# A change to a kernel

A Trainium2 kernel in raw Bass. Each change is traced through the code before it is run; then its result is given, and at the end why.

## The inputs

From the reference program:

~~~python
D_MODEL = 1024
BATCH = 1
SEQ = 512
DEPTH = 1
CONV_WIDTH = D_MODEL
CONV_K = 3
HEAD_DIM = 64
N_Q_HEADS = 8
N_KV_HEADS = 2
GQA_GROUP = N_Q_HEADS // N_KV_HEADS
WINDOW = 128
BLOCK = WINDOW
ROPE_THETA = 10000.0
Q_WIDTH = N_Q_HEADS * HEAD_DIM
KV_WIDTH = N_KV_HEADS * HEAD_DIM
D_FF = 2816
FFN_CONV_K = 3
EPS = 1e-5
IN_SIZES = (CONV_WIDTH, CONV_WIDTH, CONV_WIDTH, Q_WIDTH, KV_WIDTH, KV_WIDTH, D_MODEL, D_MODEL)
IN_WIDTH = sum(IN_SIZES)
IN_SPLITS = tuple(int(c) for c in np.cumsum(IN_SIZES)[:-1])
N_SB_HEADS = 8
N_FOX_HEADS = 8
SB_WIDTH = N_SB_HEADS * HEAD_DIM
FOX_WIDTH = N_FOX_HEADS * HEAD_DIM
MIX_WIDTH = SB_WIDTH + FOX_WIDTH
IN_WIDTH_2 = 3 * SB_WIDTH + 3 * FOX_WIDTH + N_FOX_HEADS
BLOCK_Q = 128
N_MOD = 9
EPS_2 = 1e-6
_drawn_inputs = setup_inputs
def setup_inputs(seed=0):
    out = dict(first_inputs(seed))
    for name, value in second_inputs(seed + 1).items():
        if name != "x":
            out[name + "_2"] = value
    return out
def setup_inputs(seed=0):
    import zlib
    import numpy as np
    out = dict(_drawn_inputs(seed))
    spreads = {}
    factors = {'b_attn_out': 4.341,
     'sinks': 5.548,
     'norm_ffn_w': 3.777,
     'ffn_conv_b': 5.4,
     'b_mod_2': 3.639,
     'g_ffn1_2': 6.342,
     'g_mix_2': 4.565,
     'g_q_2': 8.0,
     'g_k_2': 8.0,
     'g_ffn2_2': 7.942}
    for name, (base, spread) in spreads.items():
        noise = np.random.default_rng([zlib.crc32(name.encode()), seed]).standard_normal(out[name].shape)
        drawn = base * np.exp(spread * noise) if base else spread * noise
        out[name] = jnp.asarray(drawn.astype(out[name].dtype))
    for name, factor in factors.items():
        out[name] = (out[name] * factor).astype(out[name].dtype)
    return out
~~~

## The kernel

This version passes the check below. Parts that the changes do not touch are left out, as marked.

~~~python
from contextlib import ExitStack
import numpy as np
import concourse.bass as bass
from concourse import mybir
from concourse.alu_op_type import AluOpType as ALU
ACT = mybir.ActivationFunctionType
F32 = mybir.dt.float32
F32R = mybir.dt.float32r
I32 = mybir.dt.int32
AX_X = mybir.AxisListType.X
P = 128
SEQ = 512
TB = SEQ // P
D_MODEL = 1024
KC = D_MODEL // P
# ... lines 16 to 18 left out
FF_PARTS = (8, 8, 6)
# ... lines 20 to 38 left out
SLOTS = 4
# ... lines 40 to 55 left out
W_N = 2 * P
# ... lines 57 to 75 left out
UNITS = []
U = {}
def stage_units(name, strips):
    U[name] = len(UNITS)
    UNITS.extend(strips)
# ... lines 81 to 86 left out
def ffn_units(name, a, a0, b, b0, down):
    t0 = 0
    for part, tiles in enumerate(FF_PARTS):
        stage_units((name, "up", part), [s for t in range(t0, t0 + tiles) for s in ((a, a0 + t * P, 0, KC), (b, b0 + t * P, 0, KC))])
        stage_units((name, "down", part), [(down, t * P, t0, tiles) for t in range(KC)])
        t0 += tiles
ffn_units(0, "w_ffn_up", 0, "w_ffn_up", D_FF, "w_ffn_down")
ffn_units(1, "w1_gate_2", 0, "w1_up_2", 0, "w1_down_2")
stage_units("gate_f", [("w_in_2", IN2["ff"] + N_FOX - P, 0, KC)])
stage_units("proj", [("w_in_2", IN2[s] + t * P, 0, KC) for names in (("sq", "sk", "sv"), ("fq", "fk", "fv")) for t in range(4) for s in names])
# ... lines 97 to 103 stand in the diff
FIRST_PAIR = {r: min(q for q in range(N_PAIRS) if PAIRS[q][:2] == r) for r in RUNS}
LAST_PAIR = {r: max(q for q in range(N_PAIRS) if PAIRS[q][:2] == r) for r in RUNS}
# ... lines 106 to 111 stand in the diff
    return sum(v < u and v % 2 == u % 2 for v in PLAIN)
def slot_loads(u):
    return sum(v <= u and v % SLOTS == u % SLOTS for v in PLAIN)
def pair_set(q):
    return (q - FIRST_PAIR[PAIRS[q][:2]]) % 2
# ... lines 117 to 123 left out
def nth_half(q, h):
    if h == 0:
        return 2 * q + (q in FIRST_PAIR.values())
    return 2 * q + (2 if q in LAST_PAIR.values() else 3)
def nth_product(q, n):
    first = FIRST_PAIR[PAIRS[q][:2]]
# ... lines 130 to 136 left out
DOWN_SLOT = {f: U[f, "down", 0] % SLOTS for f in (1, 2)}
assert all(U[f, "down", p] % SLOTS == DOWN_SLOT[f] for f in (1, 2) for p in range(3))
class Entries:
    def __init__(self, f):
        def at(n, half):
            return (DOWN_SLOT[f] + n) % SLOTS * 2 + half
        self.s1, self.s3 = at(1, 0), at(1, 1)
        self.w11, self.w12 = at(0, 0), at(0, 1)
        self.s2, self.s2_raw = at(2, 0), at(2, 1)
# ... lines 146 to 151 stand in the diff
SWAP_AT = {SLOTS: 0} | {SLOTS + n + 1: n for n in range(1, 5)}
THIRD = [U[n] + 2 for n in ((0, "up", 0), (1, "up", 0), "gate_f", (2, "up", 0))]
MOD_AT = {}
for _u in range(U["mix_out"] + 2, U[0, "down", 2]):
    _m = sum(map(len, MOD_AT.values()))
    MOD_AT[_u] = list(range(_m, min(_m + (2 if 0 <= _u - U[0, "down", 0] < KC else 1), MOD_CHUNKS)))
# ... lines 158 to 162 left out
for _f in range(3):
    for _p in range(3):
        Y_FILL[_f, _p] = 16 + _f * FF_TILES + sum(FF_PARTS[:_p])
# ... lines 166 to 186 left out
def f32(t):
    return t.bitcast(F32)
def two_blocks(nc, d, out):
    ctx = ExitStack()
    with ctx:
# ... lines 192 to 195 left out
        st_hi, st_raw, st_lo, st_sum = ([None, None] for _ in range(4))
# ... lines 197 to 207 left out
        w_hi = [sb(f"w_hi{n}", [P, KC, P], F32R) for n in range(SLOTS)]
        with ExitStack() as r0:
            w_raw = [sb(f"w_raw{n}", [P, KC, P], F32, r0) for n in range(SLOTS)]
        with ExitStack() as r0:
            w_lo = [sb(f"w_lo{n}", [P, KC, P], F32R, r0) for n in range(SLOTS)]
# ... lines 213 to 310 left out
        raw_in = [sem(f"raw_in{n}") for n in range(SLOTS)]
        hi_cut, lo_cut, unit_done = sem("hi_cut"), sem("lo_cut"), sem("unit_done")
# ... lines 313 to 364 left out
        def entries(t, first, n=1):
# ... lines 366 to 369 left out
        def vcol(name, k=0):
            return vec[:, VEC[name] + k:VEC[name] + k + 1]
        def bank(b):
# ... lines 373 to 378 stand in the diff
            return w.rearrange("(k p) n -> p k n", p=P)[:, k0:k0 + n_k, c:c + P]
        def tri(banks, j):
            return ps[:, banks[TRI_BANK[j]], TRI_COL[j]:TRI_COL[j] + TRI_N[j]]
# ... lines 382 to 431 left out
                e.dma_start(vec_rows[r:r + n, t, :], flat.rearrange("(r p) -> r p", p=P)).then_inc(vec_landed[t], 16)
        def sync(e):
            x_tok = d["x"][0].rearrange("(t p) n -> p t n", p=P)
# ... lines 435 to 441 stand in the diff
                e.wait_ge(bank_read[u % 2], banks_read(u) + 1)
                for r in range(0, P, 32):
                    e.dma_start(swapped[r:r + 32, n, :], src[r ^ 32:(r ^ 32) + 32, :]).then_inc(swap_landed[n], 16)
# ... lines 445 to 458 left out
            def load_gate(q):
                n = pair_set(q)
                if q - 2 >= FIRST_PAIR[PAIRS[q][:2]] or n == 0 and q > 0:
                    before = q - 2 if q - 2 >= FIRST_PAIR[PAIRS[q][:2]] else q - 1
                    e.wait_ge(blocks_summed, 2 * before + 2)
                    e.wait_ge(strips_summed, 2 * before + 2)
                    e.wait_ge(part_lo, nth_lo(before, "a"))
                    if before == q - 1:
                        e.wait_ge(product_done, nth_product(before, 3))
                name, c, _, _ = UNITS[PAIR_UNIT[q]]
                e.dma_start(entries(st_raw[n], spot(q).w11, 2).rearrange("p (k n) -> p k n", n=P), strip(PAIR_UNIT[q])).then_inc(gate_in[n], 16)
            def load_up_top(q):
                n = pair_set(q)
                if q - 2 >= FIRST_PAIR[PAIRS[q][:2]]:
                    e.wait_ge(product_done, nth_product(q - 2, 7))
                e.dma_start(st_raw[n][:, spot(q).s3, :, :], strip(PAIR_UNIT[q] + 1)[:, 0:KH, :]).then_inc(up_in[n], 16)
            def load_up_bottom(q):
                n = pair_set(q)
                if q - 2 >= FIRST_PAIR[PAIRS[q][:2]]:
                    e.wait_ge(product_done, nth_product(q - 2, 4))
                e.dma_start(st_raw[n][:, spot(q).w22, :, :], strip(PAIR_UNIT[q] + 1)[:, KH:KC, :]).then_inc(up_in[n], 16)
            def load_pairs(run):
                first, last = FIRST_PAIR[run], LAST_PAIR[run]
                if run == RUNS[0]:
                    e.wait_ge(mod_taken, MOD_CHUNKS)
                load_gate(first)
                load_up_top(first)
                load_up_bottom(first)
                e.wait_ge(unit_done, units_before(PAIR_UNIT[first] - 1))
                load_gate(first + 1)
                e.wait_ge(unit_done, units_before(PAIR_UNIT[first]))
                load_up_top(first + 1)
                load_up_bottom(first + 1)
                load_gate(first + 2)
                for q in range(first + 2, last + 1):
                    load_up_top(q)
                    if q < last:
                        load_gate(q + 1)
                    load_up_bottom(q)
            for u in range(SLOTS, N_UNITS):
                for run in RUNS:
                    if u == PAIR_UNIT[FIRST_PAIR[run]]:
                        load_pairs(run)
                if u in IN_PAIR:
                    continue
                slot_before = max(v for v in PLAIN if v < u and v % SLOTS == u % SLOTS)
                e.wait_ge(unit_done, units_before(slot_before) + 1)
                if slot_before < u - SLOTS:
                    q = max(q for q in range(N_PAIRS) if PAIR_UNIT[q] < u) - 1
                    e.wait_ge(blocks_summed, 2 * q + 2)
                    if (u - DOWN_SLOT[PAIRS[q][0]]) % SLOTS < 2:
# ... lines 510 to 512 left out
                if U["w_o"] + SLOTS < u < U["w_o"] + SLOTS + OPEN_STRIPS:
                    e.wait_ge(raw_in[(u - 1) % SLOTS], 16 * slot_loads(u - 1))
# ... lines 515 to 530 left out
        def scalar(e):
            own = [0]
            def after_own(ins):
                ins.then_inc(act_own, 1)
                own[0] += 1
                e.wait_ge(act_own, own[0])
            cut = [0]
            def cut_hi(u):
                if u not in PLAIN or u < cut[0]:
                    return
                assert units_before(u) == units_before(cut[0])
# ... lines 542 to 548 stand in the diff
                    after_own(e.activation(rstd[:, half(h)], total_bank(h), ACT.Ln, bias=EPS_COL[EPS_OF[which]], scale=1.0 / D_MODEL))
                    e.activation(rstd[:, half(h)], rstd[:, half(h)], ACT.Exp, scale=-0.5).then_inc(rstd_set, 1)
            def norm(which, first_unit, groups=0):
# ... lines 552 to 555 left out
                if first_unit:
                    e.wait_ge(unit_done, units_before(first_unit))
# ... lines 558 to 573 left out
            def part_t(f, m):
                e.wait_ge(t_set, 4 * (f - 1) + SUM_ORDER.index(m) + 1)
                if (f, m) == (1, 0):
                    e.wait_ge(mod_turned, sum(MOD_BANKS))
                e.activation(t_hi[:, m, :, :], t_raw[:, m, :, :], ACT.Copy).then_inc(t_hi_set, 1)
            def residual(u0, which=None):
# ... lines 580 to 585 stand in the diff
                        e.wait_ge(bank_read[u % 2], banks_read(u) + 1)
                        e.activation(t_b[c % 2][:, :], x[:, c, :], ACT.Square).then_inc(squared, 1)
                    elif which:
# ... lines 589 to 605 left out
            def first_hi(h, c):
# ... lines 607 to 609 left out
                e.activation(u_hi[:, c, half(h)], half_bank(h, c), ACT.Copy, scale=GAIN["mix"](c)).then_inc(half_hi if h == 0 else u_hi_set, 1)
# ... lines 611 to 624 left out
            for n, c in enumerate(QKV):
                u = U["qkv"] + n
                cut_hi(u + 2)
                e.wait_ge(unit_done, units_before(u) + 1)
# ... lines 629 to 631 left out
                e.activation(dst, ubank(u), ACT.Identity, bias=vcol("b_in", IN1["q"] // P + c)).then_inc(bank_read[u % 2], 1)
                if n < 4:
                    for v in (2 * n, 2 * n + 1):
                        e.wait_ge(x_turned, v + 1)
                        e.activation(x[:, v, :], bank(2 + v % 2), ACT.Copy).then_inc(x_set, 1)
                if n == 2:
                    e.wait_ge(first_in, 16)
                    e.wait_ge(v_turned, 1)
                    e.activation(v1[:, :, :], bank(6).rearrange("p (t n) -> p t n", n=P), ACT.Copy).then_inc(v_set, 1)
# ... lines 641 to 645 left out
            def stage_heads(n, q_src, k_src, v_src):
                e.activation(q_hi2, q_src, ACT.Copy, scale=SCALE).then_inc(q_hi_set, 1)
                e.activation(k_hi2, k_src, ACT.Copy).then_inc(q_hi_set, 1)
                if v_src is not None:
                    stage_values(v_src)
            def stage_values(v_src):
                for h in range(2):
                    cols = slice(HEAD_DIM * h, HEAD_DIM * (h + 1))
                    e.activation(v_hi[:, :, h, cols], v_src(h), ACT.Copy).then_inc(v_hi_set, 1)
# ... lines 655 to 661 left out
            def win_cut(n):
                e.wait_ge(w_turned, n + 1)
                for b, at, w in win_pieces(n):
                    e.activation(w_p_hi[:, at:at + w], ps[:, b, 0:w], ACT.Copy).then_inc(p_hi_set, 1)
            e.wait_ge(row_landed, 32)
            for r in range(4):
                for j in range(2):
                    t = 2 * r + j
                    for s, sec in enumerate(("cc", "cx", "cb", "gc")):
# ... lines 671 to 685 left out
                        if step == 5:
                            for h in range(2):
                                e.wait_ge(w_valued, 2 * r + h + 1)
                                e.activation(q1[own_rows(h), r, :], bank(O_BANKS[h])[own_rows(1 - h)], ACT.Copy).then_inc(w_low, 1)
                        cut_hi(u + 2)
                        if sec == "cc":
                            e.wait_ge(unit_done, units_before(u) + 1)
                            e.wait_ge(y_lo_set, max(0, t - 1))
                            e.activation(t_b[j][:, :], ubank(u), ACT.Identity, bias=vcol("b_in", IN1["cc"] // P + t)).then_inc(bank_read[u % 2], 1)
                        elif sec == "cb":
                            e.wait_ge(bank_read[u % 2], banks_read(u) + 1)
                            e.activation(y_hi[:, t, :], t_b[j][:, :], ACT.Copy).then_inc(y_hi_set, 1)
                        elif sec == "gc":
                            e.wait_ge(unit_done, units_before(u) + 1)
                            e.activation(g_conv[:, t, :], ubank(u), ACT.Sigmoid, bias=vcol("b_in", IN1["gc"] // P + t)).then_inc(bank_read[u % 2], 1)
            for c in range(KC // 2):
# ... lines 702 to 705 left out
                e.activation(o_hi[:, c, :], q1[:, c, :], ACT.Copy).then_inc(o_hi_set, 1)
            for c in range(KC):
                cut_hi(U["conv_out"] + c + 2)
            for t in range(KC):
                u = U["merge"] + 2 * t
                cut_hi(u + 2)
                e.wait_ge(unit_done, units_before(u) + 1)
                if t >= 2:
                    e.wait_ge(y_lo_set, Y_FILL["merge"] + t - 1)
                e.activation(t_b[t % 2][:, :], ubank(u), ACT.Sigmoid, bias=vcol("b_in", IN1["ga"] // P + t)).then_inc(bank_read[u % 2], 1)
                cut_hi(u + 3)
                e.wait_ge(hidden_set, t + 1)
                e.activation(y_hi[:, t, :], t_b[t % 2][:, :], ACT.Copy).then_inc(y_hi_set, 1)
            residual(U["mix_out"], "ffn0")
            def part_gate(q):
                n = pair_set(q)
                e.wait_ge(gate_in[n], 16 * pair_loads(q))
                e.activation(entries(st_hi[n], spot(q).w11, 2), entries(st_raw[n], spot(q).w11, 2), ACT.Copy).then_inc(part_hi, 1)
            def part_sums(q):
                n = pair_set(q)
                e.wait_ge(strips_summed, 2 * q + 1)
                e.wait_ge(strips_summed, 2 * q + 2)
                e.activation(entries(st_hi[n], spot(q).s1, 2), entries(st_raw[n], spot(q).s1, 2), ACT.Copy).then_inc(part_hi, 1)
            def part_second(q):
                n = pair_set(q)
                e.wait_ge(blocks_summed, 2 * q + 1)
                e.activation(entries(st_hi[n], spot(q).s2), entries(st_sum[n], spot(q).s2_raw), ACT.Copy).then_inc(part_hi, 1)
            def part_last(q):
                n = pair_set(q)
                e.wait_ge(blocks_summed, 2 * q + 2)
                e.activation(entries(st_hi[n], spot(q).w22, 2), entries(st_raw[n], spot(q).w22, 2), ACT.Copy).then_inc(part_hi, 1)
            def beside_plain(f, part, t):
                if (f, part) in TOKEN_RUNS and t == 1:
# ... lines 739 to 748 stand in the diff
            def finish(q):
                e.wait_ge(pair_hidden, q + 1)
                e.activation(y_hi[:, PAIRS[q][2], :], pair_tile(q)[:, :], ACT.Copy).then_inc(y_hi_set, 1)
            def keep_sum(q):
# ... lines 753 to 755 left out
                e.activation(t_sb(q), pair_bank(q, 0), ACT.Copy).then_inc(kept, 1)
            def pairs(f, part):
                first, last = FIRST_PAIR[f, part], LAST_PAIR[f, part]
                for q in range(first, last + 1):
                    if q > first:
                        part_sums(q)
                        part_second(q)
# ... lines 763 to 765 left out
                    e.activation(q1_sb, pair_bank(q, 0), ACT.Copy).then_inc(kept, 1)
                    part_last(q)
                    tokens = (f, part) in TOKEN_RUNS and q == first
# ... lines 769 to 790 left out
                    e.activation(q1_sb, pair_bank(q, 2), ACT.Copy).then_inc(kept, 1)
                second_silu(last)
                finish(last)
            def ffn(f, last=None):
                for part, tiles in enumerate(FF_PARTS):
                    u0 = U[f, "up", part]
                    y0 = Y_FILL[f, part]
                    for t in range(PLAIN_TILES[f][part] if f else tiles):
# ... lines 799 to 802 left out
                        e.wait_ge(unit_done, units_before(u) + 1)
                        e.wait_ge(y_lo_set, y0 + t - 1)
                        if f == 0:
                            e.activation(t_a[j][:, 2:2 + SEQ], ubank(u), ACT.Copy).then_inc(bank_read[u % 2], 1)
                            e.wait_ge(hidden_pre, KC + g + 1)
                            e.activation(t_b[j][:, :], t_b[j][:, :], ACT.Silu).then_inc(hidden_act, 1)
                        else:
# ... lines 810 to 812 left out
                            e.activation(t_b[j][:, :], ubank(u), ACT.Silu).then_inc(bank_read[u % 2], 1)
# ... lines 814 to 817 left out
                        e.activation(y_hi[:, t, :], t_b[j][:, :], ACT.Copy).then_inc(y_hi_set, 1)
# ... lines 819 to 836 left out
            def stage_q(q_src, n0):
                e.activation(q_hi2, q_src, ACT.Copy, scale=SCALE).then_inc(st_q_hi, 1)
            def stage_k(k_src):
                e.activation(k_hi2, k_src, ACT.Copy).then_inc(st_q_hi, 1)
            def take_v(i):
                u = p0 + 3 * i + 2
                e.wait_ge(unit_done, units_before(u) + 1)
                if i:
                    e.wait_ge(pv_turned, i)
                e.activation(v_t, ubank(u), ACT.Copy).then_inc(proj_v, 1)
            def stage_v(i):
                u = p0 + 3 * i + 2
                e.wait_ge(pv_turned, i + 1)
                for h in range(2):
                    cols = slice(HEAD_DIM * h, HEAD_DIM * (h + 1))
                    e.activation(v_hi[:, :, h, cols], ubank(u).rearrange("p (t n) -> p t n", n=P)[:, :, cols], ACT.Copy).then_inc(st_v_hi, 1)
# ... lines 853 to 873 left out
            def fox_cut(i, n):
                e.wait_ge(fx_turned, 2 * (i - N_SB) + n + 1)
                for b, at, w in packed(slot_banks(i, n)):
                    e.activation(p_hi[n][:, at:at + w], ps[:, b, 0:w], ACT.Copy).then_inc(pt_hi, 1)
# ... lines 878 to 898 left out
            def take_q(i):
                u = p0 + 3 * i
                e.wait_ge(unit_done, units_before(u) + 1)
                e.activation(fq[:, :], ubank(u), ACT.Copy).then_inc(bank_read[u % 2], 1)
            def take_low(i):
                for n in range(2):
                    e.wait_ge(at_valued, 2 * i + n + 1)
                    e.activation(pair_out(i)[own_rows(n)], value_bank(i, n)[own_rows(1 - n)], ACT.Copy).then_inc(low_out, 1)
            def fill_head(c):
                e.wait_ge(second_out, c + 1)
                e.activation(head_hi(c), pair_out(c), ACT.Copy).then_inc(u_hi_set, 1)
            u = U["gate_f"]
            cut_hi(p0 + 2)
            e.wait_ge(unit_done, units_before(u) + 1)
            stage_q(ubank(p0), 0)
            e.wait_ge(u_lo_set, (FILL["mix2"] + 1) * KC)
            e.wait_ge(unit_done, units_before(u) + 2)
            e.activation(t_b[0][:, :], ubank(u), ACT.Copy).then_inc(bank_read[u % 2], 1)
            e.wait_ge(unit_done, units_before(p0) + 2)
# ... lines 918 to 929 left out
            e.activation(nf[:, :], bank(5), ACT.Copy, scale=-1.0).then_inc(nf_set, 1)
            for i in range(N_SB):
# ... lines 932 to 937 left out
                if i + 1 < N_SB:
                    e.wait_ge(unit_done, units_before(u) + 1)
# ... lines 940 to 945 left out
                if i + 1 < N_SB:
                    e.wait_ge(unit_done, units_before(u) + 2)
# ... lines 948 to 996 left out
            u0 = U[2, "down", 2]
            for c in range(KC + 1):
                if c < KC:
                    cut_hi(u0 + c + 2)
                for h in range(2 if c == KC else 1 if c else 0):
                    cols = half(h) if c == KC else slice(0, SEQ)
                    e.wait_ge(out_turned, c + h)
                    e.activation(out_sb[:, c - 1, cols], bank(out_bank(c - 1, h))[:, cols], ACT.Copy).then_inc(out_copied, 1)
        def vector(e):
            own = [0]
            def after_own(ins):
                ins.then_inc(dve_own, 1)
                own[0] += 1
                e.wait_ge(dve_own, own[0])
            cut = [0]
            def cut_lo(u):
                if u not in PLAIN or u < cut[0]:
                    return
                assert units_before(u) == units_before(cut[0])
                cut[0] = u + 1
                n_k = UNITS[u][3]
                e.wait_ge(hi_cut, units_before(u) + 1)
                if u == U["gate_f"]:
# ... lines 1020 to 1026 stand in the diff
                if which == "ffn1":
                    if c == 0:
                        e.tensor_scalar(ssum_b[:, :], t_b[0][:, :], w2e[:, 0:1], None, ALU.mult).then_inc(summed_b, 1)
# ... lines 1030 to 1040 left out
            def norm(which, first_unit):
                f = FILL[which]
                n0 = SQ[which] * N_NORM
                def low(c, cols=slice(0, SEQ), ready=None):
# ... lines 1045 to 1048 left out
                    dst, src, hi = u_lo[:, c, cols], scaled_tile(c)[:, cols], f32(u_hi[:, c, cols])
# ... lines 1050 to 1076 left out
            def token_sum(f, m):
                b11, b12 = (u_top[:, :, half(h)] for h in range(2))
                b21, b22 = (u_bottom[:, :, half(h)] for h in range(2))
                e.wait_ge(dve_own, own[0])
# ... lines 1081 to 1093 left out
            def token_low(f, m):
                e.wait_ge(t_hi_set, 4 * (f - 1) + m + 1)
                e.tensor_tensor(t_lo[:, m, :, :], t_raw[:, m, :, :], f32(t_hi[:, m, :, :]), ALU.subtract).then_inc(t_lo_set, 1)
            def residual(u0, gain=None, which=None):
                for c in range(KC):
# ... lines 1099 to 1105 left out
                    if u < N_UNITS - 1:
                        e.wait_ge(unit_done, units_before(u) + 1)
                    if u0 == U[1, "down", 0]:
                        e.wait_ge(x_final, c + 1)
                    halves = [half(0), half(1)] if c == KC - 1 and (which or u0 == U[2, "down", 2]) else [slice(0, SEQ)]
                    for cols in halves:
                        src = ubank(u)
                        if u == N_UNITS - 1:
                            h = halves.index(cols)
                            src = last_bank(h)
                            e.wait_ge((last_half, unit_done)[h], (1, units_before(N_UNITS))[h])
# ... lines 1117 to 1121 left out
                    if which == "ffn1" and 0 <= c - 2 < MOD_BANKS[3]:
                        mod_sum(3, c - 2)
                    if which and c < KC - 1:
# ... lines 1125 to 1130 stand in the diff
                if u0 == U[0, "down", 1]:
                    for k in range(MOD_BANKS[1]):
                        mod_sum(1, k)
                    mod_finish(0)
                    mod_finish(1)
                if u0 == U[1, "down", 0]:
# ... lines 1137 to 1197 left out
            def first_lo(h, c):
                e.wait_ge(half_hi if h == 0 else u_hi_set, c + 1)
                e.scalar_tensor_tensor(out=u_lo[:, c, half(h)], in0=half_bank(h, c), scalar=GAIN["mix"](c), in1=f32(u_hi[:, c, half(h)]),
                                       op0=ALU.mult, op1=ALU.subtract).then_inc(half_lo if h == 0 else u_lo_set, 1)
# ... lines 1202 to 1253 left out
            def stage_heads(n, q_src, k_src, v_src):
                e.wait_ge(q_hi_set, 2 * n + 1)
                e.scalar_tensor_tensor(out=q_lo2, in0=q_src, scalar=SCALE, in1=f32(q_hi2), op0=ALU.mult, op1=ALU.subtract).then_inc(q_lo_set, 1)
                e.wait_ge(q_hi_set, 2 * n + 2)
                e.tensor_tensor(k_lo2, k_src, f32(k_hi2), ALU.subtract).then_inc(q_lo_set, 1)
                if v_src is not None:
                    stage_values(n, v_src)
            def stage_values(n, v_src):
                for h in range(2):
                    cols = slice(HEAD_DIM * h, HEAD_DIM * (h + 1))
                    e.wait_ge(v_hi_set, 2 * n + h + 1)
                    e.tensor_tensor(v_hi[:, :, h, own_rows(1 - h)], v_src(h), f32(v_hi[:, :, h, cols]), ALU.subtract).then_inc(v_lo_set, 1)
# ... lines 1266 to 1280 left out
            def cut_banks(pieces, n0):
                for i, (b, at, w) in enumerate(pieces):
                    e.wait_ge(p_hi_set, n0 + i + 1)
                    e.tensor_tensor(w_p_lo[:, at:at + w], ps[:, b, 0:w], f32(w_p_hi[:, at:at + w]), ALU.subtract).then_inc(p_lo_set, 1)
            e.wait_ge(row_landed, 32)
            for r in range(4):
                for j in range(2):
                    t = 2 * r + j
                    for s, sec in enumerate(("cc", "cx", "cb", "gc")):
# ... lines 1290 to 1315 left out
                        if sec == "cx":
                            e.wait_ge(unit_done, units_before(u) + 1)
# ... lines 1318 to 1322 left out
                        elif sec == "cb":
                            e.wait_ge(unit_done, units_before(u) + 1)
# ... lines 1325 to 1328 left out
                            e.tensor_tensor(y_lo[:, t, :], y, f32(y_hi[:, t, :]), ALU.subtract).then_inc(y_lo_set, 1)
            for c in range(KC // 2):
                e.wait_ge(o_hi_set, c + 1)
                e.tensor_tensor(o_lo[:, c, :], q1[:, c, :], f32(o_hi[:, c, :]), ALU.subtract).then_inc(o_lo_set, 1)
            for c in range(KC):
                u = U["conv_out"] + c
                cut_lo(u + 2)
                e.wait_ge(unit_done, units_before(u) + 1)
                e.wait_ge(bank_read[(U["conv"] + 31) % 2], banks_read(U["conv"] + 31) + 1)
                e.tensor_tensor(g_conv[:, c, :], g_conv[:, c, :], ubank(u), ALU.mult).then_inc(bank_read[u % 2], 1)
            for t in range(KC):
# ... lines 1340 to 1343 left out
                e.wait_ge(unit_done, units_before(u) + 2)
# ... lines 1345 to 1350 left out
                e.tensor_tensor(y_lo[:, t, :], t_b[j][:, :], f32(y_hi[:, t, :]), ALU.subtract).then_inc(y_lo_set, 1)
# ... lines 1352 to 1354 left out
            def low_part(q, kind, out_, raw, hi):
                e.wait_ge(part_hi, nth_hi(q, kind))
                e.tensor_tensor(out_, raw, f32(hi), ALU.subtract).then_inc(part_lo, 1)
            def part_gate(q):
                n = pair_set(q)
                low_part(q, "a", entries(st_lo[n], spot(q).low11, 2), entries(st_raw[n], spot(q).w11, 2), entries(st_hi[n], spot(q).w11, 2))
            def part_second(q):
                n = pair_set(q)
                e.wait_ge(blocks_summed, 2 * q + 2)
                low_part(q, "b", entries(st_hi[n], spot(q).s2_raw), entries(st_sum[n], spot(q).s2_raw), entries(st_hi[n], spot(q).s2))
            def part_sums(q):
                n = pair_set(q)
                low_part(q, "c", entries(st_lo[n], spot(q).s1, 2), entries(st_raw[n], spot(q).s1, 2), entries(st_hi[n], spot(q).s1, 2))
            def part_last(q):
                n = pair_set(q)
                low_part(q, "d", entries(st_lo[n], spot(q).w22, 2), entries(st_raw[n], spot(q).w22, 2), entries(st_hi[n], spot(q).w22, 2))
            def add_strips(q):
                n = pair_set(q)
                w = st_raw[n]
                e.wait_ge(up_in[n], 32 * pair_loads(q))
                e.wait_ge(gate_in[n], 16 * pair_loads(q))
                e.tensor_tensor(entries(w, spot(q).s1), entries(w, spot(q).s3), entries(w, spot(q).w22), ALU.add).then_inc(strips_summed, 1)
                e.wait_ge(strips_summed, 2 * q + 1)
                e.tensor_tensor(entries(w, spot(q).s3), entries(w, spot(q).s3), entries(w, spot(q).w11), ALU.add).then_inc(strips_summed, 1)
                e.tensor_tensor(entries(st_sum[n], spot(q).s2_raw), entries(w, spot(q).s1), entries(w, spot(q).w11), ALU.add).then_inc(blocks_summed, 1)
            def add_last(q):
                n = pair_set(q)
                e.wait_ge(blocks_summed, 2 * q + 1)
                if q > 1:
                    e.wait_ge(product_done, nth_product(q - 2, 3))
                e.tensor_tensor(entries(st_raw[n], spot(q).s4), entries(st_sum[n], spot(q).s2_raw), entries(st_raw[n], spot(q).w12), ALU.add).then_inc(blocks_summed, 1)
            def beside_plain(f, part, t):
# ... lines 1387 to 1403 stand in the diff
                    token_sum(f, 2)
            def behind_plain(f, part, t):
                if (f, part) == (0, 2) and t > 2:
                    for k in range(2 * t - 6, 2 * t - 4):
                        mod_sum(2, k)
                if (f, part) not in TOKEN_RUNS:
# ... lines 1410 to 1417 left out
            def pairs(f, part):
                first, last = FIRST_PAIR[f, part], LAST_PAIR[f, part]
                for q in range(first, last + 2):
                    before, ahead = q > first, q <= last
                    last_sums = (f, part) in TOKEN_RUNS and q == first
# ... lines 1423 to 1476 left out
            def low_hidden(q):
                t = PAIRS[q][2]
                e.wait_ge(y_hi_set, pair_y(q))
                e.tensor_tensor(y_lo[:, t, :], pair_tile(q)[:, :], f32(y_hi[:, t, :]), ALU.subtract).then_inc(y_lo_set, 1)
            def ffn(f, gain=None, last=None, final=False):
                for part, tiles in enumerate(FF_PARTS):
                    u0 = U[f, "up", part]
                    y0 = Y_FILL[f, part]
                    for t in range(PLAIN_TILES[f][part] if f else tiles):
# ... lines 1486 to 1498 left out
                        e.wait_ge(unit_done, units_before(u) + 2)
# ... lines 1500 to 1503 left out
                        e.tensor_tensor(t_b[j][:, :], t_b[j][:, :], ubank(u + 1), ALU.mult).then_inc(bank_read[(u + 1) % 2], 1)
                        within_plain(f, part, t)
                        e.wait_ge(y_hi_set, y0 + t + 1)
                        e.tensor_tensor(y_lo[:, t, :], t_b[j][:, :], f32(y_hi[:, t, :]), ALU.subtract).then_inc(y_lo_set, 1)
# ... lines 1508 to 1588 left out
            def square_low(t, c):
                e.wait_ge(head_sq, 2 * t + c + 1)
                e.tensor_tensor(sq_lo[c][:, :], t_b[c][:, :], f32(sq_hi[c][:, :]), ALU.subtract).then_inc(head_low, 1)
# ... lines 1592 to 1600 left out
            def fill_head(pos):
                e.wait_ge(u_hi_set, FILL["heads"] * KC + pos + 1)
                e.tensor_tensor(head_lo(pos), pair_out(pos), f32(head_hi(pos)), ALU.subtract).then_inc(u_lo_set, 1)
            cut_lo(p0 + 2)
            stage_q(ubank(p0), 0).then_inc(bank_read[p0 % 2], 1)
            stage_k(ubank(p0 + 1), 1).then_inc(bank_read[(p0 + 1) % 2], 1)
# ... lines 1607 to 1611 left out
            e.scalar_tensor_tensor(out=fl, in0=fa, scalar=0.0, in1=fe, op0=ALU.min, op1=ALU.subtract).then_inc(f_exp, 1)
# ... lines 1613 to 1619 left out
            for i in range(N_SB):
# ... lines 1621 to 1628 left out
                if not last:
                    stage_q(ubank(u), staged(i)).then_inc(bank_read[u % 2], 1)
# ... lines 1631 to 1634 left out
                else:
                    stage_k(ubank(u + 1), staged(i) + 1).then_inc(bank_read[(u + 1) % 2], 1)
# ... lines 1637 to 1681 left out
        def gpsimd(e):
# ... lines 1683 to 1692 left out
            e.wait_ge(unit_done, units_before(U["gate_f"]))
# ... lines 1694 to 1708 left out
            for n, at in enumerate((32, HEAD_DIM + 32)):
                rows = slice(at, at + N_FOX)
                e.wait_ge(aux_set, n + 1)
                e.tensor_tensor(gates[rows, :], nf[rows, :], f32(gates[rows, :]), ALU.subtract).then_inc(aux_set, 1)
        def tensor(e):
# ... lines 1714 to 1717 left out
            def three(out_, left, right, start, stop, skip=False):
                mm(out_, left[0], right[0], start, skip, skip=skip and not start)
                mm(out_, left[0], right[1], False, skip, skip=skip)
# ... lines 1721 to 1727 stand in the diff
                elif u >= 2 and u not in THIRD:
                    e.wait_ge(bank_read[u % 2], banks_read(u))
                for k in range(n_k):
                    if within and k == within[0]:
# ... lines 1732 to 1738 stand in the diff
                    mm(ps[:, b, 0:2 * P], ones_r[:, :], mask_win[:, :], True, True)
            def unit_pair(u, acts, ready):
                for v in (u, u + 1):
                    e.wait_ge(lo_cut, units_before(v) + 1)
                    if v >= 2:
                        e.wait_ge(bank_read[v % 2], banks_read(v))
                for k in range(KC):
                    e.wait_ge(u_hi_set, ready + k + 1)
                    for v in (u, u + 1):
                        c = v % SLOTS
                        mm(ubank(v), w_hi[c][:, k, :], acts(k)[0], k == 0, False)
                        mm(ubank(v), w_lo[c][:, k, :], acts(k)[0], False, False)
                    e.wait_ge(u_lo_set, ready + k + 1)
                    for v in (u, u + 1):
                        ins = mm(ubank(v), w_hi[v % SLOTS][:, k, :], acts(k)[1], False, k == KC - 1)
                        if k == KC - 1:
                            ins.then_inc(unit_done, 1)
            def gate_trio(u, ready):
                for v in (u, u + 1, u + 2):
                    e.wait_ge(lo_cut, units_before(v) + 1)
# ... lines 1759 to 1761 left out
                for k in range(KC):
                    last = k == KC - 1
                    e.wait_ge(u_hi_set, ready + k + 1)
                    for n in (1, 0, 2):
# ... lines 1766 to 1768 left out
                        if last:
                            e.wait_ge(u_lo_set, ready + k + 1)
                            mm(ubank(u + n), w[n][:, k, :], u_lo[:, k, :], False, True).then_inc(unit_done, 1)
# ... lines 1772 to 1796 left out
            def half_strip(u, h, k):
                if k == 0 and h == 0:
                    e.wait_ge(lo_cut, units_before(u) + 1)
                e.wait_ge(half_lo if h == 0 else u_lo_set, k + 1)
                ins = three(ubank(u)[:, half(h)], (w_hi[u][:, k, :], w_lo[u][:, k, :]), (u_hi[:, k, half(h)], u_lo[:, k, half(h)]), k == 0, k == KC - 1)
                if k == KC - 1 and h == 1:
                    ins.then_inc(unit_done, 1)
# ... lines 1804 to 1869 left out
            def win_scores(r):
# ... lines 1871 to 1877 left out
                for b in range(TB):
                    bs, ks = slice(b * P, (b + 1) * P), slice(max(b - 1, 0) * P, (b + 1) * P)
                    own = regs[b] if b else [reg[:, P:W_N] for reg in regs[b]]
# ... lines 1881 to 1931 left out
            def fourth_product(q):
                hi, lo = st_hi[pair_set(q)], st_lo[pair_set(q)]
# ... lines 1934 to 1937 left out
            def third_product(q):
                hi, lo = st_hi[pair_set(q)], st_lo[pair_set(q)]
# ... lines 1940 to 1944 left out
            def pairs(f, part):
# ... lines 1946 to 1948 left out
                for q in range(first, last + 1):
                    hi, lo = st_hi[pair_set(q)], st_lo[pair_set(q)]
# ... lines 1951 to 2170 left out
            def last_unit(u):
                c, n_k = u % SLOTS, UNITS[u][3]
# ... lines 2173 to 2181 left out
            u0 = U[2, "down", 2]
# ... lines 2183 to 2208 left out
~~~

## The check

Each version is built for the chip and then run in the instruction-level simulator with its race detector on. The run must end, and the outputs must be finite and agree with the reference within bounds. A version can fail by a data race, a semaphore race, a deadlock, NaN or inf, wrong values, a read of memory that it has not written, or a refusal by the build. The simulator fills memory that was never written with NaN and refuses most reads of bytes that still belong to an earlier tile.

## Change 1, to the kernel above

~~~diff
--- before.py
+++ after.py
@@ -97,7 +97,7 @@
 stage_units("w_o", [("w_o_2", t * P, 0, KC) for t in range(KC)])
 ffn_units(2, "w2_gate_2", 0, "w2_up_2", 0, "w2_down_2")
 N_UNITS = len(UNITS)
-PLAIN_TILES = {1: (3, 1, 1), 2: (3, 1, 1)}
+PLAIN_TILES = {1: (3, 0, 0), 2: (3, 0, 0)}
 RUNS = [(f, p) for f in (1, 2) for p in range(3) if PLAIN_TILES[f][p] < FF_PARTS[p]]
 PAIRS = [(f, p, t) for f, p in RUNS for t in range(PLAIN_TILES[f][p], FF_PARTS[p])]
 N_PAIRS = len(PAIRS)
@@ -106,6 +106,7 @@
 PAIR_UNIT = [U[f, "up", p] + 2 * t for f, p, t in PAIRS]
 IN_PAIR = {u + n for u in PAIR_UNIT for n in range(2)}
 PLAIN = [u for u in range(N_UNITS) if u not in IN_PAIR]
+HOSTED = {U[f, "down", p] + c for f, p in RUNS if (FF_PARTS[p] - PLAIN_TILES[f][p]) % 2 == 0 for c in range(SLOTS)}
 def units_before(u):
     return sum(v < u for v in PLAIN)
 def banks_read(u):
@@ -146,6 +147,7 @@
         self.low11, self.low12 = at(2, 0), at(2, 1)
         self.w22, self.s4 = at(3, 0), at(3, 1)
 ENTRIES = {f: Entries(f) for f in (1, 2)}
+BEFORE_RUN = {U[f, "down", p - 1]: (f, p) for f, p in RUNS if PLAIN_TILES[f][p] == 0}
 KH = KC // 2
 SUM_ORDER = (0, 1, 3, 2)
 TOKEN_RUNS = [run for run in RUNS if run[1] == 0]
@@ -373,6 +375,17 @@
             return ps[:, b, :]
         def ubank(u):
             return ps[:, {U["w_o"] + 2: 3, U["w_o"] + 3: LATE_BANK, **dict.fromkeys(THIRD, AUX)}.get(u, u % 2), :]
+        def strip_tile(u, own, host):
+            if u not in HOSTED:
+                return own[u % SLOTS]
+            n = u % SLOTS
+            return host[0][:, 2 * n:2 * n + 2, :, :].rearrange("p a k n -> p (a k) n")
+        def raw_tile(u):
+            return strip_tile(u, w_raw, st_raw)
+        def hi_tile(u):
+            return strip_tile(u, w_hi, st_hi)
+        def lo_tile(u):
+            return strip_tile(u, w_lo, st_lo)
         def strip(u):
             name, c, k0, n_k = UNITS[u]
             w = d[name] if len(d[name].shape) == 2 else d[name][0]
@@ -435,7 +448,7 @@
             def load_x(tb):
                 e.dma_start(x_in[:, tb, :], x_tok[:, tb, :]).then_inc(x_landed[tb], 16)
             def load_strip(u):
-                e.dma_start(w_raw[u % SLOTS][:, 0:UNITS[u][3], :], strip(u)).then_inc(raw_in[u % SLOTS], 16)
+                e.dma_start(raw_tile(u)[:, 0:UNITS[u][3], :], strip(u)).then_inc(raw_in[u % SLOTS], 16)
             def swap_halves(n):
                 u = U["qkv"] + (n + 1 if n else 0)
                 src = q1[:, n - 1, :] if n else k1[:, 0, :]
@@ -542,7 +555,7 @@
                 cut[0] = u + 1
                 n_k = UNITS[u][3]
                 e.wait_ge(raw_in[u % SLOTS], 16 * slot_loads(u))
-                e.activation(w_hi[u % SLOTS][:, 0:n_k, :], w_raw[u % SLOTS][:, 0:n_k, :], ACT.Copy).then_inc(hi_cut, 1)
+                e.activation(hi_tile(u)[:, 0:n_k, :], raw_tile(u)[:, 0:n_k, :], ACT.Copy).then_inc(hi_cut, 1)
             def root(which):
                 for h in range(2):
                     e.wait_ge(total_done, 2 * SQ[which] + h + 1)
@@ -580,6 +593,8 @@
                 for c in range(KC):
                     u = u0 + c
                     cut_hi(u + 2)
+                    if c == KC - 3 and u0 in BEFORE_RUN:
+                        prepare_run(*BEFORE_RUN[u0])
                     if which and c >= 2:
                         e.wait_ge(summed, SQ[which] * N_SUM + c - 1)
                     if which and c < KC - 1:
@@ -739,10 +754,12 @@
                     part_t(f, 0)
                     part_t(f, 1)
                 if (f, part) in RUNS and t == PLAIN_TILES[f][part] - 1:
-                    first = FIRST_PAIR[f, part]
-                    part_gate(first)
-                    part_sums(first)
-                    part_second(first)
+                    prepare_run(f, part)
+            def prepare_run(f, part):
+                first = FIRST_PAIR[f, part]
+                part_gate(first)
+                part_sums(first)
+                part_second(first)
             def second_silu(q):
                 e.wait_ge(gates_set, nth_half(q, 1))
                 e.activation(pair_tile(q)[:, half(1)], pair_tile(q)[:, half(1)], ACT.Silu).then_inc(hidden_act, 1)
@@ -1020,7 +1037,7 @@
                     w = w_hi[u % SLOTS]
                     e.tensor_tensor(w[:, :, 0:N_FOX], w_raw[u % SLOTS][:, :, P - N_FOX:P], f32(w[:, :, P - N_FOX:P]), ALU.subtract).then_inc(lo_cut, 1)
                     return
-                e.tensor_tensor(w_lo[u % SLOTS][:, 0:n_k, :], w_raw[u % SLOTS][:, 0:n_k, :], f32(w_hi[u % SLOTS][:, 0:n_k, :]), ALU.subtract).then_inc(lo_cut, 1)
+                e.tensor_tensor(lo_tile(u)[:, 0:n_k, :], raw_tile(u)[:, 0:n_k, :], f32(hi_tile(u)[:, 0:n_k, :]), ALU.subtract).then_inc(lo_cut, 1)
             def add_square(which, c):
                 n = SQ[which] * N_SUM + c
                 e.wait_ge(squared, SQ[which] * N_SQ + c + 1)
@@ -1125,6 +1142,8 @@
                         add_square(which, c)
                     for m in MOD_AT.get(u, ()):
                         mod_chunk(m)
+                    if c == KC - 3 and u0 in BEFORE_RUN:
+                        prepare_run(*BEFORE_RUN[u0])
                     if u0 == U[0, "down", 1] and c in (2, 3, 4):
                         for k in range(2 * c - 4, min(2 * c - 2, MOD_BANKS[0])):
                             mod_sum(0, k)
@@ -1387,17 +1406,17 @@
                 if (f, part) not in RUNS or t < PLAIN_TILES[f][part] - 1:
                     return
                 first = FIRST_PAIR[f, part]
-                if (f, part) in TOKEN_RUNS:
-                    part_gate(first)
-                    add_strips(first)
-                    add_last(first)
-                    part_second(first)
-                else:
-                    add_strips(first)
-                    add_last(first)
-                    part_gate(first)
-                    part_second(first)
-                    part_sums(first)
+                part_gate(first)
+                add_strips(first)
+                add_last(first)
+                part_second(first)
+            def prepare_run(f, part):
+                first = FIRST_PAIR[f, part]
+                add_strips(first)
+                add_last(first)
+                part_gate(first)
+                part_second(first)
+                part_sums(first)
             def within_plain(f, part, t):
                 if (f, part) in TOKEN_RUNS and t == 2:
                     part_sums(FIRST_PAIR[f, part])
@@ -1721,7 +1740,7 @@
                 return mm(out_, left[1], right[0], False, stop or skip, skip=skip)
             def unit(u, acts, ready=None, within=None):
                 n_k = UNITS[u][3]
-                c = u % SLOTS
+                hi, lo = hi_tile(u), lo_tile(u)
                 e.wait_ge(lo_cut, units_before(u) + 1)
                 if u == U["w_o"] + OPEN_STRIPS:
                     e.wait_ge(p_cut, cuts_before(N_STEPS - 1) + 3)
@@ -1732,7 +1751,7 @@
                         within[1]()
                     if ready:
                         e.wait_ge(ready[0], ready[1] + k + 1)
-                    ins = three(ubank(u), (w_hi[c][:, k, :], w_lo[c][:, k, :]), acts(k), k == 0, k == n_k - 1)
+                    ins = three(ubank(u), (hi[:, k, :], lo[:, k, :]), acts(k), k == 0, k == n_k - 1)
                 ins.then_inc(unit_done, 1)
             def keep_busy(n, b=2):
                 for _ in range(n):
~~~

### Trace

1. The hunks, in order.
- `PLAIN_TILES`: parts 1 and 2 of ffn 1 and 2 go from 1 plain tile to 0. `PAIRS`, `PLAIN` and every count built on them shift.
- `HOSTED`: the first four down strips of each run with an even pair count.
- `BEFORE_RUN`: maps the down part before a run with no plain tile to that run.
- `strip_tile`, `raw_tile`, `hi_tile`, `lo_tile`: a hosted strip lives in `st_raw[0]`, `st_hi[0]`, `st_lo[0]`, at entries 2n and 2n+1.
- `load_strip`, `cut_hi`, `cut_lo`, `unit`: use those tiles.
- Scalar and vector `residual`: call `prepare_run` at c = 5.
- Scalar and vector `beside_plain`: the non-token preparation moves into `prepare_run`.

2. Counts. `FF_PARTS` is (8, 8, 6), so pairs per run go from 5, 7, 5 to 5, 8, 6 for each f. With f = 1, q runs 0..4, 5..12, 13..18; with f = 2, it runs 19..23, 24..31, 32..37. `pair_set` is (q − first) % 2. In an 8-pair or 6-pair run the last pair is in set 1 and the second to last in set 0. `HOSTED` therefore covers down parts 1 and 2, c = 0..3, and not part 0. `UNITS` does not change, so the `DOWN_SLOT` asserts still hold.

3. Are the hosted views legal? `st_raw[n][:, spot(q).s3, :, :]` shows a 4-D tile of eight entries, each KH by P. `[:, 2*n:2*n+2]` rearranged to `p (a k) n` gives [P, 8, 128], contiguous and partition-first. Slices `0:n_k` with n_k 8 or 6 fit. Scalar and vector already take entries of these same tensors as operands. The views are legal.

4. Which memory is set 1? The two `with ExitStack() as r0` blocks release `w_raw` before allocating `w_lo`, which suggests that raw and lo share bytes. The `Entries` slot arithmetic fits set 1 lying over the `w_*` slots. The lines that build `st_*` are left out. On this reading, hosting in set 0 is needed because the last pair now occupies set 1.

5. Hosted load, c = 0 of (1,1). `slot_before` is c = 4 of down part 0, well below u − 4, so the branch is taken. `q = max(...) - 1` is pair 11, in set 0, the host. `blocks_summed` ≥ 24 is waited. The remaining waits there are partly in left-out lines 510 to 512; they are keyed on q and the slot, and pair 11 is the right occupant. Before the change the same expression named set 1's occupant, also correctly.

6. Strips c = 4..7 go to `w_raw`, last used by pair 12. Their `slot_before` is u − 4, so only `unit_done` ≥ `units_before(u - 4) + 1` is waited. Is pair 12 finished then? The hosted unit's last matmul, which increments `unit_done`, is issued on TensorE behind the pair's products, and the Trainium skill's TensorE page states that matmuls start and complete in program order. The products follow the hi and low parts that read the raw bytes, and the hidden value feeding the down strip needs every product. The overwrite is ordered.

7. The reverse reuse: q = 13, first of (1,2), goes in set 0, where the strips of down part 1 were hosted. `load_gate(13)` takes `before = 12` and waits only on pair 12, in set 1. Does anything wait for hosted strips c = 0..3? On the sync queue, loads c = 4..7 stand earlier and wait for `unit_done` of c = 0, 1, 2 and 3. All four are consumed before `load_pairs` starts. `part_gate` writes `st_hi[0]` after `gate_in`, and `add_strips` writes after `up_in`, so they inherit that order. The same holds at q = 32, and at q = 19 with more distance.

8. Set 1 of the next run: `load_gate(first + 1)` waits `units_before(PAIR_UNIT[first] - 1)`. That unit is now down c = 7, so c = 0..6 are done. The gate goes to slot +0 (c = 4), its low part to slot +2 (c = 6); both are done. `load_up_top` and `load_up_bottom` wait `units_before(PAIR_UNIT[first])`, so c = 7 is done, which frees slot +3.

9. Can `prepare_run` deadlock? Vector at c = 5 runs `add_strips`, needing `up_in` of the first pair. Sync issues those loads after strip c = 7, whose load needs only `unit_done` of c = 3. `add_last` for q = 5 needs a product of pair 3, of an earlier run. Scalar needs `gate_in`, `strips_summed` 2q+2 and `blocks_summed` 2q+1; vector makes both sums before its `part_gate` waits on `part_hi`. No cycle appears.
TensorE meanwhile runs c = 6 and 7. It needs cuts of c = 7, and scalar's `cut_hi(u + 2)` at c = 5 is before `prepare_run`. The vector cut and bank increment are in left-out lines placed earlier in the loop body.

10. Orders and counters. Scalar's `prepare_run` is gate, sums, second, as before. Vector's is add, gate, second, sums, the former non-token branch. The `nth_hi` and `nth_lo` bodies are left out, but each engine's order is kept. The token branch in `beside_plain` matches the old one. `within_plain` still does the token `part_sums`. No removed wait is found.

11. The cut asserts: at c = 6 `cut_hi(u + 2)` names a pair unit, not in `PLAIN`, and returns. Next is down c = 0 of the new run; every unit between is in a pair, so `units_before` agrees. `raw_in[u % SLOTS]` counts plain strips wherever they live, and same-slot loads are separated by `unit_done`. No increment can stand in for another.

12. Definitions: both `residual` functions precede `prepare_run` in text, but early calls such as `U["mix_out"]` are not keys of `BEFORE_RUN`, so the name is resolved only later.

13. Does some user of a hosted strip bypass the helpers? `last_unit` handles c = 7, not hosted. `unit_pair`, `gate_trio` and `half_strip` print up, gate or early units. The `gate_f` cut uses `w_raw` and is not hosted. `y_hi[:, 0, :]` is now written by `finish(first)` after `pair_hidden`, behind products that follow the last down unit, so the previous readers are done.

14. Left-out risk: whether `out_sb` or another late buffer lies over set 0 during down part 2, and which banks the first pair writes after down c = 7. The printed lines show no conflict.

15. Weighing: the riskiest new access is the first pair's load of set 0 over hosted strips, closed by `e.wait_ge(unit_done, units_before(slot_before) + 1)` on c = 4..7 ahead of it in the sync queue. The forecast is a pass; a data race in the unseen aliasing is the main alternative.

Verdict before the run: it passes the check (chance of passing: 73 in 100).

### Result

The version failed with a data race.

~~~text
RaceCondition: Single-core race (core 0)
WRITE(st_raw1) without proper synchronization with prior op WRITE(w_raw1) that updates raw_in1 to 608, but this WRITE only waited on raw_in1 >= 592. Both are SDMA packets (numbered per (queue, engine) ring, over the whole run, in the order their producers registered them): prior is packets on HWDGE queue of SP (qSPDynamicHW) engines 0,1,2,3,4,5,6,7,8,9,10,11,12,13,14,15 (#278 on engine 0); current is packets on HWDGE queue of SP (qSPDynamicHW) engines 0,1,2,3,4,5,6,7,8,9,10,11,12,13,14,15 (#282 on engine 0): same ring (engine 0), but no packet from #278 up to (not including) #282 carries DMB o [cut]
Prior Instruction I-581 :  SP DMACopy wait:S[unit_done]>=148 out=[dt.float32@w_raw1_set:[[1024, 128], [128, 8], [1, 128]]] in=[dt.float32@in_w1_down_2_set+896:[[1024, 128], [131072, 8], [1, 128]]] queue=qSPDynamicHW mode=Copy oob_is_err=True cce_op=AluOpType.bypass single_packet=False ant_dge_precooked=True  update:S[raw_in1]+=16
Current Instruction I-590 :  SP DMACopy wait:S[unit_done]>=151 out=[dt.float32@st_raw1_set+2048:[[4096, 128], [128, 8], [1, 128]]] in=[dt.float32@in_w1_gate_2_set+1152:[[2816, 128], [360448, 8], [1, 128]]] queue=qSPDynamicHW mode=Copy oob_is_err=True cce_op=AluOpType.bypass single_packet=False ant_dge_precooked=True  update:S[gate_in1]+=16
~~~

## Trying a fix

The prior write, I-581, loads column 896 of `w1_down_2`: strip c = 7 of down part 0, in `w_raw1`, bringing `raw_in1` to 608. The current write, I-590, loads column 1152 of `w1_gate_2`, tile 9: `load_gate(first + 1)` for pair 6, into `st_raw1`. The prior's `unit_done` wait of 148 covers strips through c = 3; the current one's 151 covers them through c = 6. Nothing proves c = 7 landed. `PAIR_UNIT[first] - 1` used to name a plain up unit, so `units_before` of it counted c = 7; with `PLAIN_TILES` at 0 it names c = 7 itself. The overlaying lines are left out, so step 8's slot separation was only likely. A repair needs c = 7 consumed before the first set 1 write. The wait for that stands one line too late; moving it covers every run through the shared `load_pairs`.

~~~diff
--- before.py
+++ after.py
@@ -498,7 +498,6 @@
                 load_up_top(first)
                 load_up_bottom(first)
-                e.wait_ge(unit_done, units_before(PAIR_UNIT[first] - 1))
+                e.wait_ge(unit_done, units_before(PAIR_UNIT[first]))
                 load_gate(first + 1)
-                e.wait_ge(unit_done, units_before(PAIR_UNIT[first]))
                 load_up_top(first + 1)
                 load_up_bottom(first + 1)
~~~

With the stronger `unit_done` wait, c = 7 has been loaded, cut and multiplied before any write to `st_raw1`, whatever the overlay is. No deadlock should follow: the first pair's three loads are issued before the wait, so `prepare_run` can end, and both cuts of c = 7 come before it. No count changes. The main risk is a second race hidden so far, around the hosted strips in set 0 or in left-out lines; it lowers the odds moderately. Chance of passing: 72 in 100.

The patched version passed the check.

The run confirms that the moved wait closes the report; it was not run on a chip. "A repair needs c = 7 consumed" goes beyond the message, which asks only that its load has landed; but if the bytes overlap both cuts must also have read them and, `w_lo` sharing bytes with `w_raw`, the products must have ended. The two `TOKEN_RUNS` did not need the move, and there `load_gate(first + 1)` now also waits for the last plain up unit. That vector's cut comes before `prepare_run` was a guess at left-out lines.

## Why change 1 failed

One ring does not order two DMAs' writes, and the Trainium skill's DMA page leaves that order to completion semaphores. Before the change, the `units_before` wait covered all eight down strips and the plain tile's gate strip, so every down load had landed. Slot by slot over `w_raw`, the gate's entry 4 is slot 2 and c = 7 is slot 1, a reading that the reported race between these two writes contradicts.

The trace in hindsight. Step 8 reached the very wait and dismissed it: "That unit is now down c = 7, so c = 0..6 are done. The gate goes to slot +0 (c = 4)". Its counts are right, but it closed on a slot-by-slot correspondence between `st_raw[1]` and `w_raw` that step 4 had offered only as a reading. It also did not compare what the same line guaranteed before the change.

Step 13's remark on c = 7 dealt only with helpers, and step 14 put the remaining risk in late buffers and banks. Step 10's "No removed wait is found" is true, but an unchanged wait had become weaker. Step 7's order for set 0 does not extend to set 1. Step 15 called the first pair's load of set 0 the riskiest new access; the reported one is the second pair's gate load into set 1. The patched version left the hosting and step 7's order as they were, and passed.

To carry over. When a constant removes the units between two phases, recompute each wait written as an offset such as `PAIR_UNIT[first] - 1` and list which DMA landings it no longer covers before a load into aliasing storage. Slot arithmetic alone does not replace that wait while the allocation is unknown.
